# A change to a kernel

A Trainium2 kernel in raw Bass. Each change is traced through the code before it is run; then its result is given, and at the end why.

## The inputs

From the reference program:

~~~python
D_MODEL = 1024
BATCH = 1
SEQ = 1024
DEPTH = 1
DEC_BATCH = 8
DEC_SEQ = 8
PAST_LEN = 8192
PAGE_SIZE = 128
HEAD_DIM = 64
N_HEADS_A = D_MODEL // 128
WIDTH_A = N_HEADS_A * HEAD_DIM
WIDTH_B = D_MODEL - WIDTH_A
MIX_WIDTH = WIDTH_A + WIDTH_B
DILATED_BRANCHES = ((128, 1), (512, 4), (2048, 16))
WIN_MAX = 2048
CONV_WIDTH = 31
D_FF = 2816
N_MEM = 256
N_HEADS_X = 4
HEAD_DIM_X = D_MODEL // N_HEADS_X
EPS = 1e-6
kernel_name = 'hybrid_dilated_conformer_decoder_step'
_drawn_inputs = setup_inputs
def setup_inputs(seed: int = 0) -> dict:
    key = jax.random.key(seed)
    ks = iter(jax.random.split(key, 48))
    nrm = lambda shape, scale: jax.random.normal(next(ks), shape, jnp.float32) * scale
    gain = lambda shape: 1.0 + nrm(shape, 0.02)
    w_buf = min(WIN_MAX, PAST_LEN)
    L = DEPTH
    return {
        'x_prompt': nrm((BATCH, SEQ, D_MODEL), 1.0),
        'x_sample': nrm((DEC_BATCH, DEC_SEQ, D_MODEL), 1.0),
        'mem_prompt': nrm((BATCH, N_MEM, D_MODEL), 1.0),
        'cache_win_k': nrm((L, DEC_BATCH, w_buf, N_HEADS_A, HEAD_DIM), 1.0),
        'cache_win_v': nrm((L, DEC_BATCH, w_buf, N_HEADS_A, HEAD_DIM), 1.0),
        'cache_conv': nrm((L, DEC_BATCH, CONV_WIDTH - 1, WIDTH_B), 0.5),
        'cache_mem_k': nrm((L, DEC_BATCH, N_MEM, N_HEADS_X, HEAD_DIM_X), 1.0),
        'cache_mem_v': nrm((L, DEC_BATCH, N_MEM, N_HEADS_X, HEAD_DIM_X), 1.0),
        'ffn1_norm': gain((L, D_MODEL)),
        'ffn1_gate': nrm((L, D_MODEL, D_FF), D_MODEL ** -0.5),
        'ffn1_up': nrm((L, D_MODEL, D_FF), D_MODEL ** -0.5),
        'ffn1_down': nrm((L, D_FF, D_MODEL), D_FF ** -0.5),
        'mix_norm': gain((L, D_MODEL)),
        'w_in': nrm((L, D_MODEL, 3 * WIDTH_A + 2 * WIDTH_B), D_MODEL ** -0.5),
        'conv_w': nrm((L, CONV_WIDTH, WIDTH_B), CONV_WIDTH ** -0.5),
        'conv_b': nrm((L, WIDTH_B), 0.02),
        'conv_ln_g': gain((L, WIDTH_B)),
        'conv_ln_b': nrm((L, WIDTH_B), 0.02),
        'w_out': nrm((L, MIX_WIDTH, D_MODEL), MIX_WIDTH ** -0.5),
        'xattn_norm': gain((L, D_MODEL)),
        'mem_norm': gain((L, D_MODEL)),
        'w_cq': nrm((L, D_MODEL, N_HEADS_X * HEAD_DIM_X), D_MODEL ** -0.5),
        'w_ck': nrm((L, D_MODEL, N_HEADS_X * HEAD_DIM_X), D_MODEL ** -0.5),
        'w_cv': nrm((L, D_MODEL, N_HEADS_X * HEAD_DIM_X), D_MODEL ** -0.5),
        'w_co': nrm((L, N_HEADS_X * HEAD_DIM_X, D_MODEL), (N_HEADS_X * HEAD_DIM_X) ** -0.5),
        'ffn2_norm': gain((L, D_MODEL)),
        'ffn2_gate': nrm((L, D_MODEL, D_FF), D_MODEL ** -0.5),
        'ffn2_up': nrm((L, D_MODEL, D_FF), D_MODEL ** -0.5),
        'ffn2_down': nrm((L, D_FF, D_MODEL), D_FF ** -0.5),
        'final_norm': gain((D_MODEL,)),
    }
def setup_inputs(seed=0):
    import zlib
    import numpy as np
    out = dict(_drawn_inputs(seed))
    spreads = {}
    factors = {'ffn1_norm': 6.81,
     'mix_norm': 2.694,
     'conv_b': 3.682,
     'conv_ln_g': 50.52,
     'conv_ln_b': 59.304,
     'xattn_norm': 23.089,
     'mem_norm': 8.644,
     'ffn2_norm': 26.368,
     'final_norm': 25.104,
     'cache_win_k': 2.756,
     'cache_win_v': 3.339}
    for name, (base, spread) in spreads.items():
        noise = np.random.default_rng([zlib.crc32(name.encode()), seed]).standard_normal(out[name].shape)
        drawn = base * np.exp(spread * noise) if base else spread * noise
        out[name] = __import__('jax').numpy.asarray(drawn.astype(out[name].dtype))
    for name, factor in factors.items():
        out[name] = (out[name] * factor).astype(out[name].dtype)
    return out
~~~

## The kernel

This version passes the check below. Parts that the changes do not touch are left out, as marked.

~~~python
from collections import defaultdict
from contextlib import ExitStack
import concourse.bass as bass
import numpy as np
from concourse import mybir
F32 = mybir.dt.float32
F32R = mybir.dt.float32r
ALU = mybir.AluOpType
ACT = mybir.ActivationFunctionType
AX = mybir.AxisListType
P = 128
D = 1024
KT = D // P
SEQ, NB, TS = 1024, 8, 8
TSAMP = NB * TS
T = SEQ + TSAMP
CHUNKS = [(0, 384), (384, 384), (768, T - 768)]
NC = len(CHUNKS)
# ... lines 19 to 22 left out
CT = WA // P
CONVW = 31
PAD = CONVW - 1
NMEM, HX, HDX = 256, 4, 256
# ... lines 27 to 33 left out
QT = SEQ // P
MT = NMEM // P
SLOTS = 4
# ... lines 37 to 48 left out
def prompt_bias():
    part = np.arange(P)
# ... lines 51 to 57 left out
def sample_bias():
    part = np.arange(P)
# ... lines 60 to 62 left out
    pos = np.concatenate([blocks, np.broadcast_to(WBUF + np.arange(TS), (2, TS))], axis=1)
    d = WBUF + np.arange(TS)[None, :, None] - pos[:, None, :]
# ... lines 65 to 68 left out
    return b.reshape(2 * H * TS, NKEY).astype(np.float32)
def decoder_layer(nc, I, O):
    ctx = ExitStack()
    def sem(name):
        return ctx.enter_context(nc.semaphore(name))
    def alloc(stack, name, shape, dt=F32):
        return stack.enter_context(nc.sbuf_tensor(name, shape, dt))
    z = nc.dram_tensor("z_scratch", (20 * P, T), F32).ap()
    zx = nc.dram_tensor("zx_scratch", (KT * P, T), F32).ap()
    mix = nc.dram_tensor("mix_scratch", (KT * P, T), F32).ap()
    mixx = nc.dram_tensor("mixx_scratch", (KT * P, T), F32).ap()
    mkT = nc.dram_tensor("mkT_scratch", (KT * P, NMEM), F32).ap()
    x = alloc(ctx, "x", [P, KT, T])
    raw = alloc(ctx, "raw", [P, 2, KT, P])
    wh = alloc(ctx, "wh", [P, SLOTS, KT, P], F32R)
    wl = alloc(ctx, "wl", [P, SLOTS, KT, P], F32R)
    ident = alloc(ctx, "ident", [P, P])
    ones = alloc(ctx, "ones", [P, P])
    vecs = alloc(ctx, "vecs", [P, 60])
    taps = alloc(ctx, "taps", [P, CT, CONVW])
# ... lines 89 to 95 stand in the diff
        with ExitStack() as f:
            bh = alloc(f, "bh", [P, 2, KT, P], F32R)
            bl = alloc(f, "bl", [P, 2, KT, P], F32R)
            hidh = alloc(f, "hidh", [P, 2, T], F32R)
            hidl = alloc(f, "hidl", [P, 2, T], F32R)
            sg = alloc(f, "sg", [P, 2, 384])
            ht = alloc(f, "ht", [P, 2, 384])
            sq = alloc(f, "sq", [P, 4, 384])
            tb = alloc(f, "tb", [P, 3, 384])
            rs = alloc(f, "rs", [P, NC, 384])
        with ExitStack() as f:
# ... lines 107 to 111 left out
            taps_in = alloc(f, "taps_in", [CONVW, WA])
            cc_in = alloc(f, "cc_in", [4 * PAD, 2, WA])
# ... lines 114 to 117 left out
            vvT = xin[:, 0:2].rearrange("p a (k n) -> p (a k) n", n=NMEM)
        with ExitStack() as f:
            stage = alloc(f, "stage", [P, 2, T])
        with ExitStack() as f:
            mixin = alloc(f, "mixin", [P, NC, KT, 384])
        with ExitStack() as f:
            ytok = alloc(f, "ytok", [P, 2, D])
# ... lines 125 to 133 stand in the diff
        ucs = alloc(g, "ucs", [4 * PAD, 3, WA])
        mrs = alloc(g, "mrs", [P, NC, 384])
        mu = alloc(g, "mu", [P, NC, 384])
    early.close()
    ahead = ExitStack()
    sbias = alloc(ahead, "sbias", [P, NKEY])
    Qall = alloc(ahead, "Qall", [P, CT, TSAMP])
    Kall = alloc(ahead, "Kall", [P, CT, TSAMP])
    Kw = [alloc(ahead, "Kw0", [P, OB + RB, WA])]
    with ExitStack() as g:
        qT = alloc(g, "qT", [P, 2, SEQ])
        kTp = alloc(g, "kTp", [P, 2, SEQ])
        vT = alloc(g, "vT", [P, 2, SEQ])
        pb = alloc(g, "pb", [P, 2, 2, BW])
        qs = alloc(g, "qs", [P, 2, SEQ])
        kc = alloc(g, "kc", [P, 2, SEQ])
        vc = alloc(g, "vc", [P, 2, SEQ])
# ... lines 151 to 155 left out
        oT = alloc(g, "oT", [P, 2, SEQ])
        stat = alloc(g, "stat", [P, 4, 3, 2])
        O2 = alloc(g, "O2", [P, 2, 2, HD])
        ks = alloc(g, "ks", [P, 2, CT, TSAMP])
        kvs = alloc(g, "kvs", [TSAMP, 2, WA])
# ... lines 161 to 192 left out
    ps = ctx.enter_context(nc.psum_tensor("ps", [P, 8, 512], F32))
# ... lines 194 to 197 left out
    unit_done = sem("unit_done")
# ... lines 199 to 201 left out
    OUT = O
    W = {n: I[n].rearrange("o (k p) n -> p (o k) n", p=P) for n in
         ("ffn1_gate", "ffn1_up", "ffn2_gate", "ffn2_up", "w_in", "w_out", "w_cq", "w_ck", "w_cv", "w_co")}
    DOWN = {n: I[n].rearrange("o f n -> (o f) n") for n in ("ffn1_down", "ffn2_down")}
    plan = [("w_ck", 8), ("w_cv", 8), ("ffn1", 6 * FG), ("w_in", 20), ("w_out", 8), ("w_cq", 8), ("w_co", 8),
            ("ffn2", 6 * FG)]
    UNIT, COL, ROW = {}, {}, {}
    u = c = r = 0
    for n, k in plan:
        UNIT[n], COL[n], ROW[n] = u, c, r
# ... lines 212 to 214 left out
    class Sems:
        def __init__(self, tag, shared=None, base=None):
            self.tag, self.made, self.base = tag, {} if shared is None else shared, defaultdict(int, base or {})
        def __getitem__(self, n):
            if n not in self.made:
                self.made[n] = sem(f"{self.tag}_{n}")
            return self.made[n]
    S = {n: Sems(n) for n in ("st", "mk", "conv", "pa", "sa", "xa", "xs")}
    def of_norm(nc_, split=True):
        return {"sq": KT * nc_, "summed": KT * nc_, "var": nc_, "std": nc_, "rstd": nc_,
                "t": KT * nc_ * split, "hi": KT * nc_ * split, "h": KT * nc_}
    def of_proj(n, stored):
        return {"part": 2 * n, "free": 3 * n} | {f"st{w}": 8 * stored for w in range(2)}
    of_split = {"hi": NC * KT, "h": NC * KT, "in0": 16, "in1": 16, "in2": 16}
    of_ffn = {"gate": 4 * FG, "up": 4 * FG, "prod": 6 * FG, "res": NC * KT * FG, "sg": 6 * FG, "hhi": 6 * FG,
              "hid": 6 * FG, "down": (NC * KT - 1) * FG}
# ... lines 231 to 237 stand in the diff
        for name, v in adds.items():
            base[name] += v
    block = ctx.enter_context(nc.Block())
    x_tok = I["x_prompt"].rearrange("b t d -> (b t) d")
    xs_tok = I["x_sample"].rearrange("b t d -> (b t) d")
    mem_tok = I["mem_prompt"].rearrange("b t d -> (b t) d")
    rows = [("ffn1_norm", G_FFN1, 8), ("mix_norm", G_MIX, 8), ("xattn_norm", G_X, 8), ("mem_norm", G_MEM, 8),
            ("ffn2_norm", G_FFN2, 8), ("final_norm", G_FIN, 8), ("conv_b", V_CB, 4), ("conv_ln_g", V_LG, 4),
            ("conv_ln_b", V_LB, 4)]
# ... lines 247 to 255 left out
    WN, WP = len(wsteps), len(wsteps) // 2
# ... lines 257 to 266 left out
    def turns(n):
        p, t = wsteps[n]
        own = [("p", h, 0) for h in range(2)]
        early = {WP - 3: [("f", 1, 0), ("f", 1, 1)], WP - 2: [("v", 1, 0), ("v", 1, 1)],
# ... lines 271 to 305 left out
    def _(sp):
        def load_unit(parity, split_needed, src, dst=None):
            sp.wait_ge(w_split, split_needed)
            sp.dma_start(raw[:, parity] if dst is None else dst, src).then_inc(raw_full[parity], 16)
        def ffn_loads(name):
            u0 = UNIT[name]
            gate, up, down = W[f"{name}_gate"], W[f"{name}_up"], DOWN[f"{name}_down"]
            with sp.Fori(0, FG) as i:
                for j in range(6):
                    if j < 4:
                        src = (gate, up)[j % 2][:, :, bass.ds(i * (2 * P) + (j // 2) * P, P)]
                        dst = None
                    else:
                        src = down[bass.ds(i * (2 * P) + (j - 4) * P, P), :]
                        dst = raw[:, j % 2].rearrange("p k n -> p (k n)")
# ... lines 321 to 342 left out
        L, Z = S["load"], S["st"]
        def load_tile(m):
# ... lines 345 to 351 left out
            src = mem_tok[m * P:m * P + n, :] if m < MT else x_tok[t * P:t * P + n, :] if t < QT else xs_tok
            sp.dma_start(xin[0:n, m % 3, :], src).then_inc(L[f"in{m % 3}"], 16)
# ... lines 354 to 357 left out
        for name, c0, n in rows:
# ... lines 359 to 365 left out
        sp.dma_start(cc_in[:], cache_conv).then_inc(S["conv"]["cc_in"], 16)
# ... lines 367 to 375 left out
        with sp.Fori(0, H // 4) as i:
            for p in range(2):
                sp.wait_ge(A["s_full"], i * WN + WP * (p + 1))
                for dst, r0 in ((vT, 2 * CT), (kTp, CT), (qT, 0)):
                    sp.dma_start(dst[:, p], z[bass.ds(i * (2 * P) + (r0 + p) * P, P), 0:SEQ]).then_inc(A[f"in{p}"], 16)
# ... lines 381 to 385 left out
        sp.dma_start(sbias[:], I["sample_bias"]).then_inc(B["bias"], 16)
        for dst, r0 in ((Qall, 0), (Kall, CT)):
            sp.dma_start(dst[:], z[r0 * P:(r0 + CT) * P, SEQ:T].rearrange("(k p) t -> p k t", p=P)
                         ).then_inc(B["qk_in"], 16)
        def load_rows(dst, n, b, done):
            c = win_c[n][bass.ds(b, 1), :, :].rearrange("b w e -> (b w) e")
            old = c[0:OLD, :].rearrange("(n g s) e -> g s n e", g=16, s=16)[:, 0:8]
            for n_ in range(OB):
                sp.dma_start(dst[:, n_, :], old[:, :, n_]).then_inc(done, 16)
            sp.dma_start(dst[:, OB:OB + RB, :], c[OLD:WBUF, :].rearrange("(p r) e -> p r e", r=RB)).then_inc(done, 16)
        def load_keys(b, slot):
            load_rows(Kw[slot], "k", b, B[f"k{slot}"])
        def load_values(b, slot, row):
            sp.wait_ge(B["v_used"], b + 1)
            load_rows(Vw[:, slot], "v", b, B[f"v{slot}"])
            sp.dma_start(Vn[:, slot], win_s["v"][bass.ds(row, TS), :]).then_inc(B[f"v{slot}"], 16)
# ... lines 402 to 408 left out
        sp.wait_ge(B["s_full"], NB)
# ... lines 410 to 417 left out
        X = S["xa"]
# ... lines 419 to 430 left out
        sp.dma_start(cq[:], zx[:, SEQ:T].rearrange("(k p) t -> p k t", p=P)).then_inc(Y["q_in"], 16)
        with sp.Fori(0, 2) as i:
# ... lines 433 to 437 left out
            sp.dma_start(cV[:].rearrange("p b j e -> p b (j e)"),
                         mem_c["v"][bass.ds(i * 4, 4)].rearrange("b p j e -> p b (j e)")).then_inc(Y["v"], 16)
# ... lines 440 to 445 left out
        yp = OUT["y_prompt"].rearrange("b t d -> (b t) d")
        for t in range(QT + 1):
            n = P if t < QT else TSAMP
            sp.wait_ge(F["tok"], F.base["tok"] + 2 * (t + 1))
            dst = yp[t * P:t * P + n, :] if t < QT else OUT["y_sample"].rearrange("b t d -> (b t) d")
            sp.dma_start(dst, ytok[0:n, t % 2, :]).then_inc(F[f"out{t % 2}"], 16)
# ... lines 452 to 454 left out
    def _(pool):
# ... lines 456 to 486 left out
        def sort_classes():
            A = S["pa"]
            with pool.Fori(0, H // 4) as i:
                for p in range(2):
# ... lines 491 to 494 left out
                    for src, dst in ((kTp, kc), (vT, vc)):
                        if p == 0 and dst is vc:
                            pool.wait_ge(phase_end, 3 * 4)
                        pool.tensor_copy(dst[:, p].rearrange("c (r s) -> c r s", r=DIL),
                                         src[:, p].rearrange("c (s r) -> c r s", r=DIL)).then_inc(A["sorted"], 1)
# ... lines 500 to 507 left out
    def _(pe):
# ... lines 509 to 572 left out
        L, Z, C, M = S["load"], S["st"], S["conv"], S["mk"]
# ... lines 574 to 610 left out
        def kv_tokens(j):
            src = (kvT, vvT)[j]
# ... lines 613 to 663 left out
        for c, (c0, n) in enumerate(CHUNKS):
# ... lines 665 to 667 left out
        for c, (c0, w) in enumerate(CHUNKS):
# ... lines 669 to 772 left out
        with pe.Fori(0, NB // SQ) as i:
# ... lines 774 to 778 left out
            def key_group(q, g):
# ... lines 780 to 782 left out
                bank = bank_of(key_job(q, g))
# ... lines 784 to 807 left out
            def probabilities(q, part):
# ... lines 809 to 811 left out
                bank = bank_of(j)
# ... lines 813 to 861 left out
        X = S["xa"]
# ... lines 863 to 952 left out
        for t in range(QT + 1):
            n = P if t < QT else TSAMP
            pe.wait_ge(F["h"], F.base["h"] + KT * ([c for c, (c0, w) in enumerate(CHUNKS) if t * P < c0 + w][0] + 1))
# ... lines 956 to 963 left out
    def _(act):
        def norm(s, chunks, src, sqt, rst, tbt, hit, split=True):
            for what, c, m in norm_order(len(chunks)):
                c0, n = chunks[c]
                if what == "sq":
# ... lines 969 to 971 left out
                    act.activation(sqt[:, j % 4, 0:n], src[:, m, c0:c0 + n], ACT.Square).then_inc(s["sq"], 1)
# ... lines 973 to 975 left out
                elif what == "tile" and split:
                    j = c * KT + m
                    act.wait_ge(s["t"], s.base["t"] + j + 1)
                    act.copy(hit[:, m, c0:c0 + n], tbt[:, j % 3, 0:n]).then_inc(s["hi"], 1)
        def ffn(name, s):
            c0_ = COL[name]
            with act.Fori(0, FG) as i:
                def silu(j):
# ... lines 984 to 987 left out
                    else:
                        act.wait_ge(unit_done, i * 4 + (SLOTS + c0_ + 2 * f + 1))
                    act.wait_ge(s["prod"], s.base["prod"] + i * 6 + (j + 1))
                    act.activation(sg[:, j % 2, 0:n], ps[:, 2 * (j % 2), 0:n], ACT.Silu).then_inc(s["sg"], 1)
                def hi(j):
                    f, c = divmod(j, NC)
                    c0, n = CHUNKS[c]
                    act.wait_ge(s["prod"], s.base["prod"] + i * 6 + (j + 3))
                    act.copy(hidh[:, f, c0:c0 + n], ht[:, j % 2, 0:n]).then_inc(s["hhi"], 1)
# ... lines 997 to 1001 left out
        def store_proj(name, s, stg, nunits, first, dst):
            with act.Fori(0, nunits // 4) as i:
                for w in range(4):
                    act.wait_ge(s[f"st{w % 2}"], s.base[f"st{w % 2}"] + i * 32 + 16 * (w // 2 + 1))
                    for c, (c0, n) in enumerate(CHUNKS):
                        j = w * NC + c
                        if c < NC - 1:
                            act.wait_ge(s["part"], s.base["part"] + i * 8 + (2 * (first + w) + c + 1))
                        else:
                            act.wait_ge(unit_done, i * 4 + (SLOTS + COL[name] + first + w + 1))
                        act.copy(stg[:, w % 2, c0:c0 + n], ps[:, j % 4, 0:n]).then_inc(s["free"], 1)
                    act.wait_ge(s["free"], s.base["free"] + i * 12 + (4 + NC * (first + w + 1)))
                    act.dma_start(dst[bass.ds(i * (4 * P) + w * P, P), :], stg[:, w % 2, :]
# ... lines 1015 to 1041 stand in the diff
                for k in range(KT):
                    act.copy(hh[:, k, c0:c0 + n], mixin[:, c, k, 0:n]).then_inc(s["hi"], 1)
        for w in range(2):
            act.sem_inc(S["nm"][f"st{w}"], 16)
        L, Z, M, N1 = S["load"], S["st"], S["mk"], S["n1"]
        def squares(m):
            n = tile_rows(m)
            act.wait_ge(L[f"in{m % 3}"], L.base[f"in{m % 3}"] + 16 * (m // 3 + 1))
# ... lines 1050 to 1055 left out
        def x_hi(j):
# ... lines 1057 to 1059 left out
            act.copy(hh[:, k, c0:c0 + n], tb1[:, j % 3, 0:n]).then_inc(N1["hi"], 1)
        def kv_out(u):
            act.wait_ge(unit_done, SLOTS + u + 1)
            if u == 8:
                act.wait_ge(L["xt"], L.base["xt"] + 2 * (QT + 1))
            act.copy((kvT, vvT)[u // 8][:, u % 8, :], ps[:, u % 4, 0:NMEM]).then_inc(M["kv_free"], 1)
# ... lines 1066 to 1068 left out
            if 4 <= u < 12:
                act.wait_ge(raw_full[u % 2], 16 * ((u + 4) // 2 + 1))
                act.wait_ge(w_hi, u + 4)
                act.copy(wh[:, u % 4], raw[:, u % 2]).then_inc(w_hi, 1)
        def kv_tokens(j):
            if j == 1:
                act.wait_ge(M["kvst"], 16)
            for g_ in range(4):
                t, h = divmod(g_, 2)
                act.wait_ge(M["tok_t"], 4 * j + g_ + 1)
                act.copy(kvtok[:, t, 512 * h:512 * h + 512], ps[:, 4 + g_ % 2, :]).then_inc(M["tok"], 1)
# ... lines 1080 to 1085 left out
        act.wait_ge(L["vecs"], L.base["vecs"] + 2)
        act.wait_ge(Z["mt"], 1)
        for k in range(KT):
            act.activation(mh[:, k, :], ps[:, k // 2, k % 2 * NMEM:(k % 2 + 1) * NMEM], ACT.Copy,
                           scale=vecs[:, G_MEM + k:G_MEM + k + 1]).then_inc(Z["mhi"], 1)
# ... lines 1091 to 1097 left out
        rest = list(range(2 * KT, 3 * KT))
# ... lines 1099 to 1101 left out
            rest = rest[2:]
            kv_out(u)
            if u == QT + 1:
                kv_tokens(0)
        kv_tokens(1)
        barrier(act, 1)
        ffn("ffn1", S["n1"])
        act.wait_ge(M["mkst"], 16)
# ... lines 1110 to 1117 stand in the diff
            act.wait_ge(C["ut"], k + 1)
            act.copy(ucs[0:PAD, 0, k * P:(k + 1) * P], ps[0:PAD, 4, 0:P]).then_inc(C["ucs"], 1)
            act.copy(ucs[:, 1:3, k * P:(k + 1) * P], ps[0:4 * PAD, 4, P:3 * P].rearrange("p (a c) -> p a c", a=2)
                     ).then_inc(C["ucs"], 1)
        act.wait_ge(C["ucs"], 2 * CT)
        act.dma_start(new_conv_p, ucs[0:PAD, 0, :]).then_inc(C["ucst"], 16)
        act.dma_start(new_conv_s, ucs[:, 1:3, :]).then_inc(C["ucst"], 16)
        for c, (c0, n) in enumerate(CHUNKS):
            for k in range(CT):
                act.wait_ge(C["xc"], c * CT + k + 1)
                act.activation(U[:, k, c0:c0 + n], ya[:, k, c0:c0 + n], ACT.Square).then_inc(C["sq"], 1)
        for c, (c0, w) in enumerate(CHUNKS):
            act.wait_ge(C["var"], c + 1)
# ... lines 1131 to 1140 stand in the diff
        A = S["pa"]
        act.sem_inc(A["t_free"], 2)
        act.sem_inc(A["kst"], 32)
        for a in range(2):
            act.wait_ge(A["tok_t"], a + 1)
            act.copy(kvs[:, a, :], ps[0:TSAMP, 6 + a, :]).then_inc(A["tok_e"], 1)
        act.wait_ge(A["tok_e"], 2)
        act.dma_start(win_s["k"], kvs[:, 0, :]).then_inc(A["tokst"], 16)
        act.dma_start(win_s["v"], kvs[:, 1, :]).then_inc(A["tokst"], 16)
        with act.Fori(0, H // 4) as i:
            tf = [0]
            def evac(dst):
                act.wait_ge(A["t_full"], i * WT + (tf[0] + 1))
                nb = dst.shape[1]
                act.copy(dst, ps[:, 4 + tf[0] % 2, 0:nb * P].rearrange("p (k c) -> p k c", c=P)
                         ).then_inc(A["t_free"], 1)
                tf[0] += 1
            def tokens(kind, p, half):
                if kind == "v" and half == 0:
                    act.wait_ge(A["kst"], i * 64 + (32 + 32 * p))
                dst = {"f": vfar[:, p], "v": vtok[:, p], "k": ktok}[kind]
                evac(dst[:, 4 * half:4 * half + 4, :])
                if half == 1 and kind != "f":
                    act.wait_ge(A["t_free"], i * WT + (tf[0] + 2))
                    act.dma_start(win_p[kind][:, :, bass.ds(i * (2 * P) + p * P, P)], dst[:]).then_inc(A["kst"], 16)
            def exp(n, h):
# ... lines 1167 to 1169 left out
                act.activation(Sb[:, n % 2, h, 0:w], Sb[:, n % 2, h, 0:w], ACT.Exp, bias=stat[:, n % 4, 0, h:h + 1],
                               scale=-1.0, accum_out=stat[:, n % 4, 1, h:h + 1]).then_inc(A["e"], 1)
            def store(p):
                act.wait_ge(A["o_free"], i * WN + (2 + WP * (p + 1)))
                act.dma_start(mix[bass.ds(i * (2 * P) + p * P, P), 0:SEQ], oT[:, p]).then_inc(A[f"ost{p}"], 16)
# ... lines 1175 to 1200 left out
        with act.Fori(0, NB // SQ) as i:
            def key_evac(q, g):
# ... lines 1203 to 1205 left out
                act.copy(Kc[:, g % 6, 0:w], ps[:, 0, 0:w]).then_inc(B["t_freea"], 1)
# ... lines 1207 to 1210 left out
            def prob_evac(q):
                act.wait_ge(B["t_full"], i * SJ + (prob_job(q) + 1))
                act.copy(PTs[:, 0:4, :], ps[:, 0, :].rearrange("p (k c) -> p k c", c=P)).then_inc(B["t_freea"], 1)
            def value_evac(q):
                act.wait_ge(B["v_used"], i * SQ + (q + 3))
                act.copy(OV[:], ps[:, 6, :]).then_inc(B["ov"], 1)
# ... lines 1217 to 1229 left out
        act.wait_ge(B["o_free"], 1 + 2 * NB)
# ... lines 1231 to 1239 left out
        X = S["xa"]
        act.sem_inc(X["t_free"], 2)
        act.sem_inc(X["e"], 2)
        with act.Fori(0, HX // 2) as i:
            def xexp(n):
                act.wait_ge(X["m"], i * XN + (n + 1))
                act.activation(Xb[:, n % 3, :], ps[:, n % 2, 0:NMEM], ACT.Exp, bias=xstat[:, n % 4, 1:2],
                               scale=HDX ** -0.5, accum_out=xstat[:, n % 4, 2:3]).then_inc(X["e"], 1)
# ... lines 1248 to 1267 left out
        with act.Fori(0, 2) as i:
# ... lines 1269 to 1277 left out
            act.copy(cPT[:], ps[:, 3, 0:2 * P].rearrange("p (k c) -> p k c", c=P)).then_inc(Y["pt"], 1)
            act.wait_ge(Y["o_full"], i + 2)
            act.copy(cO[:, 0:512], ps[:, 4, :]).then_inc(Y["ov"], 1)
# ... lines 1281 to 1293 left out
        norm(F, CHUNKS, x, sq, rs, tb, hh, split=False)
        for t in range(QT + 1):
            n = P if t < QT else TSAMP
            for h in range(2):
# ... lines 1298 to 1300 left out
                act.copy(ytok[0:n, t % 2, 512 * h:512 * h + 512], ps[0:n, (2 * t + h) % 4, :]).then_inc(F["tok"], 1)
    @block.vector
    def _(dve):
        def norm(s, chunks, src, sqt, rst, tbt, gain, hit, lot, split=True):
# ... lines 1305 to 1310 left out
            for what, c, m in norm_order(len(chunks)):
# ... lines 1312 to 1319 left out
                elif what == "tile":
# ... lines 1321 to 1325 left out
                    dve.scalar_tensor_tensor(out=out, in0=src[:, m, c0:c0 + n],
                                             scalar=vecs[:, gain + m:gain + m + 1], in1=rst[:, c, 0:n], op0=ALU.mult,
                                             op1=ALU.mult).then_inc(s[done], 1)
# ... lines 1329 to 1332 left out
        def ffn(name, s):
            c0_, r0_ = COL[name], ROW[name]
            with dve.Fori(0, FG) as i:
# ... lines 1336 to 1341 left out
                for j in range(2 * NC):
                    f, c = divmod(j, NC)
                    n = CHUNKS[c][1]
                    if c < NC - 1:
                        dve.wait_ge(s["up"], s.base["up"] + i * 4 + (2 * f + c + 1))
                    else:
                        dve.wait_ge(unit_done, i * 4 + (SLOTS + c0_ + 2 * f + 2))
                    dve.wait_ge(s["sg"], s.base["sg"] + i * 6 + (j + 1))
                    dve.wait_ge(s["hid"], s.base["hid"] + i * 6 + max(j, 1))
                    dve.tensor_tensor(ht[:, j % 2, 0:n], ps[:, 2 * (j % 2) + 1, 0:n], sg[:, j % 2, 0:n], ALU.mult
                                      ).then_inc(s["prod"], 1)
# ... lines 1353 to 1355 left out
                for j in range(NC * KT):
# ... lines 1357 to 1362 left out
                    dve.scalar_tensor_tensor(out=x[:, d, c0:c0 + n], in0=ps[:, 4 + j % 4, 0:n], scalar=0.5,
                                             in1=x[:, d, c0:c0 + n], op0=ALU.mult, op1=ALU.add
                                             ).then_inc(s["res"], 1)
# ... lines 1366 to 1371 left out
        def add_proj(name, s):
            split_input(s)
            with dve.Fori(0, 2) as i:
                for w in range(4):
                    for c, (c0, n) in enumerate(CHUNKS):
                        j = w * NC + c
                        if c < NC - 1:
                            dve.wait_ge(s["part"], s.base["part"] + i * 8 + (2 * w + c + 1))
                        else:
                            dve.wait_ge(unit_done, i * 4 + (SLOTS + COL[name] + w + 1))
                        xt = x[:, bass.ds(i * 4 + w, 1), c0:c0 + n]
                        dve.tensor_tensor(xt, ps[:, j % 4:j % 4 + 1, 0:n], xt, ALU.add).then_inc(s["free"], 1)
        dve.sem_inc(S["n1"]["prod"], 2)
        dve.sem_inc(S["n1"]["res"], 4)
        dve.sem_inc(S["n1"]["free"], 4)
        dve.sem_inc(S["n1"]["hid"], 1)
        L, Z, C, N1 = S["load"], S["st"], S["conv"], S["n1"]
# ... lines 1389 to 1411 left out
        def x_tile(j):
# ... lines 1413 to 1419 left out
            dve.scalar_tensor_tensor(out=tb1[:, j % 3, 0:n], in0=x[:, k, c0:c0 + n],
                                     scalar=vecs[:, G_FFN1 + k:G_FFN1 + k + 1], in1=ps[:, rs_bank(c), 0:n],
                                     op0=ALU.mult, op1=ALU.mult).then_inc(N1["t"], 1)
# ... lines 1423 to 1426 left out
        for m in range(MT):
            inverse(m)
            dve.tensor_scalar(xin[:, m, :], xin[:, m, :], tstat[:, 2, m:m + 1], None, ALU.mult
                              ).then_inc(Z["scaled"], 1)
        dve.wait_ge(L["vecs_t"], L.base["vecs_t"] + 1)
        dve.tensor_copy(vecs[:], ps[:, 7, 0:60]).then_inc(L["vecs"], 1)
        dve.tensor_copy(taps[:], ps[:, 7, 64:64 + CT * CONVW].rearrange("p (k t) -> p k t", t=CONVW)
                        ).then_inc(L["vecs"], 1)
        dve.wait_ge(L["vecs"], L.base["vecs"] + 2)
        for k in range(KT):
            dve.wait_ge(Z["mhi"], k - k % 2 + 2)
            dve.scalar_tensor_tensor(out=ml[:, k, :], in0=ps[:, k // 2, k % 2 * NMEM:(k % 2 + 1) * NMEM],
                                     scalar=vecs[:, G_MEM + k:G_MEM + k + 1], in1=mh[:, k, :].bitcast(F32),
                                     op0=ALU.mult, op1=ALU.subtract).then_inc(Z["mlo"], 1)
        for t in range(QT + 1):
# ... lines 1442 to 1446 left out
                dve.wait_ge(Z["spread"], t - 1)
            dve.tensor_scalar(diag[0:n, t % 2, 0:n], ident[0:n, 0:n], tstat[0:n, 2, m:m + 1], None, ALU.mult
                              ).then_inc(Z["diag"], 1)
            for j in tile_work(t):
                x_tile(j)
        for j in range(2 * KT, 3 * KT):
            x_tile(j)
# ... lines 1454 to 1461 stand in the diff
        barrier(dve, 2)
# ... lines 1463 to 1494 stand in the diff
            dve.tensor_scalar(mu[:, c, 0:n], ps[:, LNB[c], 0:n], 1.0 / WA, None, ALU.mult).then_inc(C["mu"], 1)
            dve.wait_ge(C["mu"], c + 1)
            for k in range(CT):
                dve.tensor_tensor(ya[:, k, c0:c0 + n], ya[:, k, c0:c0 + n], mu[:, c, 0:n], ALU.subtract
                                  ).then_inc(C["xc"], 1)
        dve.wait_ge(C["xc"], CT * NC)
        for c, (c0, n) in enumerate(CHUNKS):
            dve.wait_ge(C["summed"], c + 1)
            dve.tensor_scalar(mrs[:, c, 0:n], ps[:, LNB[c], 0:n], 1.0 / WA, EPS, ALU.mult, ALU.add
                              ).then_inc(C["var"], 1)
        for c, (c0, n) in enumerate(CHUNKS):
# ... lines 1506 to 1508 left out
            for k in range(CT):
                dve.scalar_tensor_tensor(out=ya[:, k, c0:c0 + n], in0=ya[:, k, c0:c0 + n],
                                         scalar=vecs[:, V_LG + k:V_LG + k + 1], in1=mrs[:, c, 0:n], op0=ALU.mult,
                                         op1=ALU.mult).then_inc(C["ln"], 1)
# ... lines 1513 to 1518 left out
        with dve.Fori(0, H // 4) as i:
            def mask(n, h):
# ... lines 1521 to 1527 left out
                dve.tensor_tensor_reduce(out=Sb[:, n % 2, h, 0:w], in0=ps[:, 2 * h + n % 2, 0:w],
                                         in1=pb[:, p, h, BW - w:BW],
                                         scale=-0.125, scalar=3.0e38, op0=ALU.add, op1=ALU.min,
# ... lines 1531 to 1564 left out
        dve.tensor_tensor(halves[:], ident[:, 0:64], ident[:, 64:P], ALU.add).then_inc(B["qz"], 1)
        dve.memset(Qc[:], 0.0).then_inc(B["qz"], 1)
        dve.wait_ge(B["qz"], 2)
        dve.wait_ge(B["bias"], 16)
        dve.wait_ge(B["qk_in"], 32)
        with dve.Fori(0, NB // SQ) as i:
            def queries(q):
# ... lines 1572 to 1574 left out
                for h in range(H):
                    rows_ = slice(64 * (h % 2), 64 * (h % 2) + 64)
                    dve.tensor_copy(Qc[rows_, :, h // 2, h * TS:(h + 1) * TS],
                                    Qall[rows_, h // 2, bass.ds(i * (SQ * TS) + q * TS, 2 * TS)]
                                    .rearrange("p (q t) -> p q t", t=TS)).then_inc(B["q"], 1)
# ... lines 1580 to 1584 left out
            def swap(dst, src, need):
                for half in range(2):
                    dve.tensor_copy(sstat[64 * half:64 * half + 64, dst:dst + 1],
                                    sstat[64 - 64 * half:128 - 64 * half, src:src + 1]).then_inc(B["mx"], 1)
# ... lines 1589 to 1599 left out
            def normalise(q):
                dve.wait_ge(B["e"], i * SQ + (q + 1))
                swap(4, 3, i * (4 * SQ) + (4 * q + 4))
                dve.tensor_tensor(sstat[:, 5:6], sstat[:, 3:4], sstat[:, 4:5], ALU.add).then_inc(B["d"], 1)
# ... lines 1604 to 1606 left out
                dve.tensor_scalar(Ss[:], Ss[:], sstat[:, 6:7], None, ALU.mult).then_inc(B["p"], 1)
            def output(q):
                dve.wait_ge(B["ot"], i * SQ + (q + 1))
                for hf in range(2):
                    rows_ = slice(64 * hf, 64 * hf + 64)
                    src = ps[rows_, 7, 0:CT * 80].rearrange("p (k c) -> p k c", c=80)[:, :, hf * TS:(hf + 1) * TS]
                    dve.tensor_copy(oS[rows_, :, bass.ds(i * SQ + q, 1), :].rearrange("p k o t -> p k (o t)"), src
                                    ).then_inc(B["o_free"], 1)
            def prob_evac(q):
                dve.wait_ge(B["t_full"], i * SJ + (prob_job(q) + 2))
                dve.tensor_copy(PTs[:, 4, :], ps[:, 1, 0:P])
                dve.tensor_copy(PTs[0:TS, HB, :], ps[0:TS, 1, P:2 * P]).then_inc(B["t_freed"], 1)
# ... lines 1619 to 1642 left out
        X = S["xa"]
# ... lines 1644 to 1646 left out
        with dve.Fori(0, HX // 2) as i:
            def xmax(n):
                dve.wait_ge(X["s_full"], i * XN + (n + 1))
                dve.tensor_reduce(xstat[:, n % 4, 0:1], ps[:, n % 2, 0:NMEM], AX.X, ALU.max).then_inc(X["mx"], 1)
# ... lines 1651 to 1683 left out
        with dve.Fori(0, 2) as i:
# ... lines 1685 to 1695 left out
            dve.tensor_reduce(cstat[:, 0:1], ps[:, 2, 0:NMEM], AX.X, ALU.max).then_inc(Y["mx"], 1)
            dve.wait_ge(Y["mx"], i + 1)
            dve.tensor_scalar(cstat[:, 1:2], cstat[:, 0:1], -(HDX ** -0.5), None, ALU.mult).then_inc(Y["m"], 1)
# ... lines 1699 to 1701 left out
            dve.tensor_scalar(cS[:], cS[:], cstat[:, 3:4], None, ALU.mult).then_inc(Y["p"], 1)
# ... lines 1703 to 1705 left out
            for h in range(HX):
                src = ps[:, 6 + h // 2, (h % 2) * 2 * P:(h % 2 + 1) * 2 * P].rearrange("p (k b c) -> p k b c", k=2, b=4)
# ... lines 1708 to 1716 left out
        norm(F, CHUNKS, x, sq, rs, tb, G_FIN, hh, hl, split=False)
# ... lines 1718 to 1743 left out
~~~

## The check

Each version is built for the chip and then run in the instruction-level simulator with its race detector on. The run must end, and the outputs must be finite and agree with the reference within bounds. A version can fail by a data race, a semaphore race, a deadlock, NaN or inf, wrong values, a read of memory that it has not written, or a refusal by the build. The simulator fills memory that was never written with NaN and refuses most reads of bytes that still belong to an earlier tile.

## Change 1, to the kernel above

~~~diff
--- before.py
+++ after.py
@@ -89,7 +89,7 @@
     G_FFN1, G_MIX, G_X, G_MEM, G_FFN2, G_FIN = (8 * j for j in range(6))
     V_CB, V_LG, V_LB = 48, 52, 56
     early = ExitStack()
-    Us = alloc(early, "Us", [P, CT, NB, PAD + TS])
+    Us = alloc(early, "Us", [P, CT, PAD + TS, NB])
     with ExitStack() as g:
         hh = alloc(g, "hh", [P, KT, T], F32R)
         hl = alloc(g, "hl", [P, KT, T], F32R)
@@ -125,9 +125,12 @@
         with ExitStack() as f:
             U = alloc(f, "U", [P, CT, T])
             ya = alloc(f, "ya", [P, CT, T])
-            sq3 = alloc(f, "sq3", [P, 4, 384])
-            tb3 = alloc(f, "tb3", [P, 3, 384])
-            rs3 = alloc(f, "rs3", [P, NC, 384])
+            work3 = alloc(f, "work3", [P, 21, 192])
+            flat3 = work3[:].rearrange("p a n -> p (a n)")
+            sq3, tb3, rs3 = (flat3[:, a * 384:b * 384].rearrange("p (a n) -> p a n", n=384)
+                             for a, b in ((0, 4), (4, 7), (7, 10)))
+            prod = flat3[:, 0:2 * SEQ].rearrange("p (a n) -> p a n", n=SEQ)
+            tapped = flat3[:, 2 * SEQ:2 * SEQ + CONVW * TSAMP].rearrange("p (t n) -> p t n", t=CONVW)
             stage3 = alloc(f, "stage3", [P, 2, T])
     with ExitStack() as g:
         cct = alloc(g, "cct", [P, CT, 2, 4 * PAD])
@@ -231,7 +234,8 @@
     of_tiles = {"t": NC * KT, "hi": NC * KT, "h": NC * KT}
     shared, base = {}, defaultdict(int)
     for n, adds in (("load", {"in0": 64, "in1": 64, "in2": 48, "xt": 2 * (QT + 1)}), ("n1", of_tiles | of_ffn),
-                    ("nm", of_norm(NC) | of_proj(20, 12)), ("so", of_split | of_proj(8, 0)),
+                    ("nm", of_norm(NC) | of_proj(20, 12)),
+                    ("cp", {"prod": CT * (CONVW - 1), "t": CT, "res": 2 * CT}), ("so", of_split | of_proj(8, 0)),
                     ("nx", of_norm(NC) | of_proj(8, 8)), ("sc", of_split | of_proj(8, 0)),
                     ("n2", of_norm(NC) | of_ffn), ("fin", of_norm(NC, False))):
         S[n] = Sems("g", shared, base)
@@ -1015,27 +1019,51 @@
                                   ).then_inc(s[f"st{w % 2}"], 16)
             for w in range(2):
                 act.wait_ge(s[f"st{w}"], s.base[f"st{w}"] + 8 * nunits + 16)
-        def gate_units(s):
-            C = S["conv"]
-            with act.Fori(0, CT // 2) as i:
-                for w in range(4):
-                    k = bass.ds(i * 2 + w // 2, 1)
-                    for c, (c0, n) in enumerate(CHUNKS):
-                        bank = (w * NC + c) % 4
-                        if c < NC - 1:
-                            act.wait_ge(s["part"], s.base["part"] + i * 8 + (2 * w + c + 1))
-                        else:
-                            act.wait_ge(unit_done, i * 4 + (SLOTS + COL["w_in"] + w + 1))
-                        if w % 2:
-                            act.activation(ya[:, k, c0:c0 + n], ps[:, bank:bank + 1, 0:n], ACT.Sigmoid
-                                           ).then_inc(s["free"], 1)
-                            continue
-                        np_ = min(n, SEQ - c0)
-                        cp = act.copy(U[:, k, PAD + c0:PAD + c0 + np_], ps[:, bank:bank + 1, 0:np_])
-                        if np_ < n:
-                            cp = act.copy(Us[:, k, :, PAD:PAD + TS],
-                                          ps[:, bank:bank + 1, np_:n].rearrange("p o (b t) -> p o b t", t=TS))
-                        cp.then_inc(s["free"], 1)
+        def project_in(s):
+            C, V, todo = S["conv"], S["cp"], [(k, t) for k in range(CT) for t in range(1, CONVW)]
+            def gate_unit(w, c, bank):
+                k, (c0, n) = w // 2, CHUNKS[c]
+                if w % 2:
+                    act.activation(ya[:, k, c0:c0 + n], ps[:, bank, 0:n], ACT.Sigmoid).then_inc(s["free"], 1)
+                    return
+                np_ = min(n, SEQ - c0)
+                cp = act.copy(U[:, k, PAD + c0:PAD + c0 + np_], ps[:, bank, 0:np_])
+                if np_ < n:
+                    cp = act.copy(Us[:, k, PAD:PAD + TS, :], ps[:, bank, np_:n].rearrange("p (b t) -> p t b", t=TS))
+                cp.then_inc(s["free"], 1)
+            def stored_unit(m, c, bank):
+                st, (c0, n) = s[f"st{m % 2}"], CHUNKS[c]
+                if c == 0:
+                    act.wait_ge(st, s.base[f"st{m % 2}"] + 16 * (m // 2 + 1))
+                act.copy(stage3[:, m % 2, c0:c0 + n], ps[:, bank, 0:n]).then_inc(s["free"], 1)
+                if c == NC - 1:
+                    act.wait_ge(s["free"], s.base["free"] + 4 + NC * (2 * CT + m + 1))
+                    act.dma_start(z[m * P:(m + 1) * P, :], stage3[:, m % 2, :]).then_inc(st, 16)
+            def product(k, t):
+                act.wait_ge(C["glu"], 2 * k + 2)
+                j = k * (CONVW - 1) + t - 1
+                if j >= 2:
+                    act.wait_ge(C["tap"], k * CONVW + t - 2 if t > 2 else k * CONVW - 2 + t)
+                act.activation(prod[:, j % 2, :], U[:, k, t:t + SEQ], ACT.Copy, scale=taps[:, k, t:t + 1]
+                               ).then_inc(V["prod"], 1)
+            made = 0
+            for w in range(5 * CT):
+                for c in range(NC):
+                    slot = w * NC + c
+                    if c < NC - 1:
+                        act.wait_ge(s["part"], s.base["part"] + 2 * w + c + 1)
+                    else:
+                        act.wait_ge(unit_done, SLOTS + COL["w_in"] + w + 1)
+                    if w < 2 * CT:
+                        gate_unit(w, c, slot % 4)
+                    else:
+                        stored_unit(w - 2 * CT, c, slot % 4)
+                    due = max(0, (slot - 2 * NC + 1) * 12 // 5)
+                    while made < min(due, len(todo)):
+                        product(*todo[made])
+                        made += 1
+            for w in range(2):
+                act.wait_ge(s[f"st{w}"], s.base[f"st{w}"] + 8 * 3 * CT + 16)
         def split_input(s):
             for c, (c0, n) in enumerate(CHUNKS):
                 act.wait_ge(s[f"in{c}"], s.base[f"in{c}"] + 16)
@@ -1110,8 +1138,7 @@
         act.wait_ge(M["kvst"], 32)
         barrier(act, 2)
         norm(S["nm"], CHUNKS, x, sq3, rs3, tb3, hh)
-        gate_units(S["nm"])
-        store_proj("w_in", S["nm"], stage3, 3 * CT, 2 * CT, z)
+        project_in(S["nm"])
         barrier(act, 3)
         C = S["conv"]
         for k in range(CT):
@@ -1131,10 +1158,12 @@
             act.activation(mrs[:, c, 0:w], mrs[:, c, 0:w], ACT.Sqrt).then_inc(C["std"], 1)
         for k in range(CT):
             act.wait_ge(C["ln"], CT * (NC - 1) + k + 1)
-            act.activation(ya[:, k, :], ya[:, k, :], ACT.Silu, bias=vecs[:, V_LB + k:V_LB + k + 1]
-                           ).then_inc(C["ob"], 1)
+            act.activation(U[:, k, 0:SEQ], ya[:, k, 0:SEQ], ACT.Silu, bias=vecs[:, V_LB + k:V_LB + k + 1])
+            act.activation(U[:, k, SEQ:T].rearrange("p (b t) -> p t b", t=TS),
+                           ya[:, k, SEQ:T].rearrange("p (t b) -> p t b", b=NB), ACT.Silu,
+                           bias=vecs[:, V_LB + k:V_LB + k + 1]).then_inc(C["ob"], 1)
         act.wait_ge(C["ob"], CT)
-        act.dma_start(mix[CT * P:KT * P, :].rearrange("(k p) t -> p k t", p=P), ya[:]).then_inc(C["obst"], 16)
+        act.dma_start(mix[CT * P:KT * P, :].rearrange("(k p) t -> p k t", p=P), U[:]).then_inc(C["obst"], 16)
         act.wait_ge(C["obst"], 16)
         act.wait_ge(C["ucst"], 32)
         barrier(act, 4)
@@ -1454,8 +1483,8 @@
             if j == 2 * KT + 3:
                 dve.wait_ge(C["cct"], 1)
                 for k in range(CT):
-                    dve.tensor_copy(Us[:, k, :, 0:PAD], ps[:, 4 + k // 2, (k % 2) * 240:(k % 2) * 240 + 240]
-                                    .rearrange("p (b t) -> p b t", t=PAD)).then_inc(C["us"], 1)
+                    dve.tensor_copy(Us[:, k, 0:PAD, :], ps[:, 4 + k // 2, (k % 2) * 240:(k % 2) * 240 + 240]
+                                    .rearrange("p (b t) -> p t b", t=PAD)).then_inc(C["us"], 1)
         x_lo(3 * KT - 1)
         barrier(dve, 1)
         ffn("ffn1", S["n1"])
@@ -1463,32 +1492,42 @@
         dve.memset(U[:, :, 0:PAD], 0.0).then_inc(C["us"], 1)
         norm(S["nm"], CHUNKS, x, sq3, rs3, tb3, G_MIX, hh, hl)
         dve.wait_ge(C["us"], CT + 1)
-        with dve.Fori(0, CT) as i:
-            dve.wait_ge(S["nm"]["free"], i * (2 * NC) + (S["nm"].base["free"] + 4 + 2 * NC))
-            k = bass.ds(i, 1)
+        V = S["cp"]
+        def gated(k):
+            dve.wait_ge(S["nm"]["free"], k * (2 * NC) + (S["nm"].base["free"] + 4 + 2 * NC))
             dve.tensor_tensor(U[:, k, PAD:PAD + SEQ], U[:, k, PAD:PAD + SEQ], ya[:, k, 0:SEQ], ALU.mult
                               ).then_inc(C["glu"], 1)
-            dve.tensor_tensor(Us[:, k, :, PAD:PAD + TS], Us[:, k, :, PAD:PAD + TS],
-                              ya[:, k, SEQ:T].rearrange("p o (b t) -> p o b t", t=TS), ALU.mult
+            dve.tensor_tensor(Us[:, k, PAD:PAD + TS, :], Us[:, k, PAD:PAD + TS, :],
+                              ya[:, k, SEQ:T].rearrange("p (b t) -> p t b", t=TS), ALU.mult
                               ).then_inc(C["glu"], 1)
-            dve.wait_ge(C["glu"], i * 2 + 2)
-            for t in range(CONVW):
-                up = U[:, bass.ds(i, 1), t:t + SEQ].rearrange("p o t -> p (o t)")
-                us = Us[:, bass.ds(i, 1), :, t:t + TS].rearrange("p o b t -> p (o b) t")
-                yp = ya[:, bass.ds(i, 1), 0:SEQ].rearrange("p o t -> p (o t)")
-                ys = ya[:, bass.ds(i, 1), SEQ:T].rearrange("p o (b t) -> p (o b) t", t=TS)
-                w = taps[:, bass.ds(i, 1), t:t + 1].rearrange("p o t -> p (o t)")
-                for q, (src, dst) in enumerate(((up, yp), (us, ys))):
-                    if t == 0:
-                        dve.tensor_scalar(dst, src, w, vecs[:, bass.ds(i + V_CB, 1)], ALU.mult, ALU.add
-                                          ).then_inc(C["tap"], 1)
-                    else:
-                        dve.wait_ge(C["tap"], i * (2 * CONVW) + (2 * t - 1 + q))
-                        dve.scalar_tensor_tensor(out=dst, in0=src, scalar=w, in1=dst, op0=ALU.mult, op1=ALU.add
-                                                 ).then_inc(C["tap"], 1)
+        def sample_conv(k):
+            row = Us[:, k, 0:TS, :]
+            windows = bass.AP(row.tensor, row.offset, [list(row.ap[0]), [NB, CONVW], [1, TSAMP]])
+            weights = taps[:, k, :].unsqueeze(2).to_broadcast([P, CONVW, TSAMP])
+            if k >= 1:
+                dve.wait_ge(V["res"], V.base["res"] + 4 + 2 * k)
+            dve.tensor_tensor(tapped, windows, weights, ALU.mult).then_inc(V["t"], 1)
+            dve.wait_ge(V["t"], V.base["t"] + k + 1)
+            dve.tensor_reduce(ya[:, k, SEQ:T], tapped.rearrange("p t n -> p n t"), AX.X, ALU.add).then_inc(V["res"], 1)
+            dve.wait_ge(V["res"], V.base["res"] + 4 + 2 * k + 1)
+            dve.tensor_scalar(ya[:, k, SEQ:T], ya[:, k, SEQ:T], vecs[:, V_CB + k:V_CB + k + 1], None, ALU.add
+                              ).then_inc(V["res"], 1)
+        gated(0)
+        for k in range(CT):
+            dve.wait_ge(C["glu"], 2 * k + 2)
+            dve.tensor_scalar(ya[:, k, 0:SEQ], U[:, k, 0:SEQ], taps[:, k, 0:1], vecs[:, V_CB + k:V_CB + k + 1],
+                              ALU.mult, ALU.add).then_inc(C["tap"], 1)
+            for t in range(1, CONVW):
+                j = k * (CONVW - 1) + t - 1
+                dve.wait_ge(V["prod"], V.base["prod"] + 2 + j + 1)
+                dve.wait_ge(C["tap"], k * CONVW + t)
+                dve.tensor_tensor(ya[:, k, 0:SEQ], ya[:, k, 0:SEQ], prod[:, j % 2, :], ALU.add).then_inc(C["tap"], 1)
+            if k + 1 < CT:
+                gated(k + 1)
+            sample_conv(k)
         barrier(dve, 3)
         for k in range(CT):
-            dve.tensor_copy(cct[:, k].rearrange("p a (b t) -> p (a b) t", t=PAD), Us[:, k, :, TS:PAD + TS]
+            dve.tensor_copy(cct[:, k].rearrange("p a (b t) -> p t (a b)", t=PAD), Us[:, k, TS:PAD + TS, :]
                             ).then_inc(C["ug"], 1)
         for c, (c0, n) in enumerate(CHUNKS):
             dve.wait_ge(C["mean"], c + 1)
~~~

### Trace

1. The hunks, in order.
 - `Us` goes from `[P, CT, NB, PAD + TS]` to `[P, CT, PAD + TS, NB]`, same bytes.
 - `sq3`, `tb3`, `rs3`, `prod` and `tapped` become views of `work3` `[P, 21, 192]`.
 - A `cp` entry joins the shared semaphores with `prod` 120, `t` 4, `res` 8.
 - `gate_units` and `store_proj("w_in")` become the unrolled `project_in`, which also makes tap products on ScalarE.
 - The last `Silu` writes `U`, reordering samples, and the DMA to `mix` reads `U`.
 - The VectorE copies into `Us` and `cct` follow the new layout.
 - The VectorE convolution becomes `gated`, prompt adds from `prod`, and `sample_conv`.

2. Views of `work3`. It holds 21*192 = 4032 floats. `sq3` is 0:1536, `tb3` 1536:2688, `rs3` 2688:3840; `prod` is 0:2048 and `tapped` 2048:4032 (31*64 = 1984). All fit. Growth over the old 3840 floats is 768 bytes per partition.

3. Can `prod` or `tapped` overwrite norm data still in use? The first product waits `C["glu"]` >= 2. `gated(0)` comes before that and waits `free` >= base + 4 + 6, so six slots have been evacuated. The third chunk's evacuation follows `unit_done`, hence matmuls over all of `hh` and `hl`. Those need norm completed, including the reads of `tb3` and `rs3`. The chain closes the aliasing.

4. Evacuation counts. Slot is `w * NC + c`, 0 to 59, bank `slot % 4`, as the old `(w * NC + c) % 4` over four units (12 slots, divisible by 4). `part` waits 2w+c+1 and `unit_done` w+1, matching `i * 8` and `i * 4` at w = 4i + w'. For m = 11, `st1` waits 16*6 = 96 above base and the row is 11*P; the final wait is base + 96 + 16, as before. `free` rises 60, equal to `3 * n` with n = 20.

5. Shared semaphore bases. `prod` stands at base + 2 from `sem_inc(..., 2)`; the add waits base + 2 + j + 1. `res` stands at base + 4; sample convolution k waits base + 4 + 2k and then + 1. `t` has no seed and waits k + 1. Increments total 120, 4 and 8, equal to the declared adds. `prod` changes its incrementing engine from VectorE to ScalarE, with barriers 1 and 2 between the phases.

6. Could the interleaving deadlock? At slot 6 `due` is 12//5 = 2; slots 0 to 5 are already free, so `gated(0)` can run. The first product of k = 1 is number 30, needing `due` 31, at slot 18; `gated(1)` needs slots through 11. The first of k = 3 is at slot 43 and needs slots through 23. At slot 59 `due` is 129, so all 120 are made. `gated(k + 1)` also follows VectorE's adds for k, whose products were already issued. No cycle appears.

7. Sample convolution addresses. Window t begins at 8t and spans 64 elements, so the last ends at 240 + 63 = 303, the last element of one k (38*8 = 304). All steps stay within the partition. `weights` is a stride-0 read. The outputs are time-major; layer norm treats columns independently, and the final `Silu` writes `(b t)` from `(t b)`. All T columns of `U` are written before the DMA. The last square read by PE precedes `summed`, `var`, `std`, `ln`, so overwriting `U` is ordered. The first `Silu` has no increment, but the Trainium skill's PSUM page calls the ScalarE queue strict FIFO; the second one carries `ob`.

8. First writers. `Us[..., 0:PAD, :]` comes from the early copies with `us`, the rest from `gate_unit`; `U[:, :, 0:PAD]` from the memset. VectorE waits `us` >= CT + 1 before `gated(0)`, and products follow `glu`. `ya[:, k, SEQ:T]` is read as gate values by `gated(k)` and only overwritten after `glu` >= 2k + 2. Those close.

9. Is each reuse of the two `prod` halves held until its reader has finished? Producer: `if j >= 2:` then `act.wait_ge(C["tap"], k * CONVW + t - 2 if t > 2 else k * CONVW - 2 + t)`. Reader: `dve.tensor_tensor(ya..., prod[:, j % 2, :], ALU.add).then_inc(C["tap"], 1)`. The initial `tensor_scalar` brings `tap` to 31k + 1, and the add for t brings it to 31k + t + 1.
 - k = 0, t = 1: j = 0 writes half 0; its add ends at `tap` = 2.
 - t = 2: j = 1 writes half 1; its add ends at 3.
 - t = 3: j = 2 writes half 0 again. The required value is 2; the code waits 0 + 3 - 2 = 1. That value is already met by the initial `tensor_scalar`.
 - Middle, k = 1, t = 10: j = 39, half 1. The previous reader is t = 8, done at 31 + 9 = 40; the wait is 39.
 - Last, k = 3, t = 30: the reader is t = 28, done at 93 + 29 = 122; the wait is 121.

10. Boundary branch. For k = 1, t = 1: the previous reader is (0, 29), done at 30; the wait is 31 - 2 + 1 = 30. For t = 2: the reader (0, 30) is done at 31 and the wait is 31. Those two are exact, so only the `t > 2` branch is one short.

11. Does another wait close step 9? Product (0, 3) also waits `glu` >= 2, which precedes the adds. ScalarE's evacuation waits are on `part`, `unit_done` and `st`, none raised by the add (0, 1). VectorE's `prod` wait orders product before add, not add before the next overwrite. Its wait on `tap` only orders its own adds. So ScalarE's write of `prod[:, 0, :]` for t = 3 and VectorE's read of it for t = 1 have no order. The engines run independently, and ScalarE's next product may be issued while the add streams 1024 elements: by the skill's VectorE figures an fp32 `tensor_tensor` runs at one element per cycle, about 1.2 µs.

12. Weighing. Layout, bases, slot counts and aliasing hold. The short wait recurs for every t from 3 to 30 in each k, first at k = 0, t = 3. It does not block progress and leaves memory initialised; wrong sums would only be its consequence. The race detector should report the write of `prod` by ScalarE against the VectorE read first.

Verdict before the run: it fails with a data race (chance of passing: 4 in 100).

### Result

The version failed with a data race.

~~~text
RaceCondition: Single-core race (core 0)
WRITE(work3) without proper synchronization with prior op READ(work3) which is DVE instruction #568, but this WRITE is only synchronized with DVE instructions through #567.
Prior Instruction I-9558 : DVE TensorTensor wait:S[conv_tap]>=1 out=[dt.float32@ya_set:[[4352, 128], [1, 1024]]] in=[dt.float32@ya_set:[[4352, 128], [1, 1024]], dt.float32@work3_set:[[4032, 128], [1, 1024]]] op=AluOpType.add  update:S[conv_tap]++1
Current Instruction I-7110 : ACT Activation wait:S[conv_tap]>=1 out=[dt.float32@work3_set:[[4032, 128], [1, 1024]]] in=[dt.float32@U_set+3:[[4352, 128], [1, 1024]], 0, dt.float32@taps_set+3:[[124, 128], [1, 1]], 0] func=ActivationFunctionType.Copy  update:S[g_prod]++1
~~~

## Trying a fix

Step 9 found this. The message's `work3` READ is the add for t = 1, DVE #568; the WRITE is the product for t = 3 (`U_set+3`), whose wait `conv_tap` >= 1 reaches only #567. The value must be 2. `t - 1` supplies it for every t > 2; step 10's boundary values stay.

~~~diff
--- before.py
+++ after.py
@@ -1044,5 +1044,5 @@
                 j = k * (CONVW - 1) + t - 1
                 if j >= 2:
-                    act.wait_ge(C["tap"], k * CONVW + t - 2 if t > 2 else k * CONVW - 2 + t)
+                    act.wait_ge(C["tap"], k * CONVW + t - 1 if t > 2 else k * CONVW - 2 + t)
                 act.activation(prod[:, j % 2, :], U[:, k, t:t + SEQ], ACT.Copy, scale=taps[:, k, t:t + 1]
                                ).then_inc(V["prod"], 1)
~~~

The add for t - 2 raises `tap` to 31k + t - 1, which the product for t now awaits, so each half is free before it is rewritten. No deadlock follows: that add needs only products issued earlier and `gated(k)`, whose slots are already evacuated. Counts and space are unchanged. The remaining risk is a fault hidden behind the first race, such as a left-out wait on `tap`, whose total fell from 248 to 124. Chance of passing: 84 in 100.

The patched version passed the check.

The pass confirms that the one-line patch cures the fault in the simulator; it was not run on a chip. A product with `t > 2` now waits for the add that last read its half, and for no later one. The only overlap given up is the unsafe one, and the whole change stays. No other printed place needs mending. The forecast's left-out wait on `tap` was a guess, and no such fault showed.

## Why change 1 failed

The deciding rule is the code's own semaphore arithmetic together with the Trainium skill's overview page: engines run in parallel, and unsynchronized access to the same memory is a real hazard. A chip could thus overwrite products before they are added; not run.

Before the change there was no `prod` buffer: VectorE read `U` directly, multiplied and added in one instruction, and ordered its own updates of `ya` through `C["tap"]`.

The trace in hindsight. The verdict and the forecast of a data race were right. Steps 9 and 11 decided it, and the recounts in steps 9 and 10 hold. One detail of step 5 is false: `barrier(act, 1)` and `barrier(dve, 1)` come before `ffn("ffn1", ...)`, so of the two barriers it names only barrier 2 lies between VectorE's increments of `prod` there and ScalarE's in `project_in`. That one barrier still separates the two phases, and the verdict does not rest on it. Steps 3 and 7 lean partly on left-out lines for the norm's internal waits and for the PE reads behind `summed`. The patched version's pass supports the remaining layout, semaphore-base and deadlock findings in the simulator, and settles nothing about the chip.

To carry over. When one engine fills a two-slot buffer and another drains it, write the reader's semaphore value after its add, including any opening instruction that also increments it, and compare it with the producer's wait two fills later, in each branch of the wait expression.
